# A change to a kernel

A Trainium2 kernel in raw Bass. Each change is traced through the code before it is run; then its result is given, and at the end why.

## The inputs

From the reference program:

~~~python
D_MODEL = 1024
BATCH = 1
SEQ = 256
DEPTH = 1
HEAD_DIM = 64
N_Q_HEADS = 8
N_KV_HEADS = 2
Q_PER_KV = N_Q_HEADS // N_KV_HEADS
ATTN_WIDTH = N_Q_HEADS * HEAD_DIM
KV_WIDTH = N_KV_HEADS * HEAD_DIM
WINDOW = 128
ATTN_BLOCK = WINDOW
ROPE_THETA = 10000.0
CONV_WIDTH = D_MODEL - ATTN_WIDTH
CONV_K = 3
IN_PROJ_WIDTH = ATTN_WIDTH + 2 * KV_WIDTH + 3 * CONV_WIDTH
SPLITS = (ATTN_WIDTH, ATTN_WIDTH + KV_WIDTH, ATTN_WIDTH + 2 * KV_WIDTH,
          ATTN_WIDTH + 2 * KV_WIDTH + CONV_WIDTH, ATTN_WIDTH + 2 * KV_WIDTH + 2 * CONV_WIDTH)
PEER_HEADS = 8
PEER_KEYS = 128
PEER_EXPERTS = PEER_KEYS * PEER_KEYS
PEER_TOPK = 16
PEER_QDIM = 256
PEER_HALF = PEER_QDIM // 2
PEER_CHUNK = 128
N_MOD = 6
EPS = 1e-6
NEG = -1e30
N_META = 16
S5_WIDTH = D_MODEL // 2
S5_GROUP = 16
S5_GROUPS = S5_WIDTH // S5_GROUP
S5_STATE = 64
DT_MIN = 1e-3
DT_MAX = 1e-1
M_HEADS = 4
M_DK = D_MODEL // 8
M_DV = D_MODEL // 4
M_QK_WIDTH = M_HEADS * M_DK
M_V_WIDTH = M_HEADS * M_DV
M_CHUNK = 64
def setup_inputs(seed=0):
    out = dict(first_inputs(seed))
    for name, value in second_inputs(seed + 1).items():
        if name != "x":
            out[name + "_2"] = value
    return out
def setup_inputs(seed=0):
    import zlib
    import numpy as np
    out = dict(_drawn_inputs(seed))
    spreads = {}
    factors = {'norm1_g': 6.857,
     'q_norm_g': 8.0,
     'k_norm_g': 8.0,
     'sinks': 64.0,
     'attn_out_g': 8.0,
     'conv_out_g': 8.0,
     'norm2_g': 8.0,
     'peer_wq': 3.906,
     'peer_subkeys': 3.933,
     'peer_u': 4.337,
     'peer_v': 3.873,
     'qk_conv_b_2': 8.0,
     's5_lambda_re_2': 64.0,
     's5_lambda_im_2': 58.248,
     's5_log_dt_2': 60.952,
     's5_b_re_2': 64.0,
     's5_b_im_2': 64.0,
     's5_c_re_2': 64.0,
     's5_c_im_2': 64.0,
     'm_norm_g_2': 7.803,
     'ln1_b_2': 2.681,
     'b_up_2': 4.607,
     'ln2_b_2': 2.759}
    for name, (base, spread) in spreads.items():
        noise = np.random.default_rng([zlib.crc32(name.encode()), seed]).standard_normal(out[name].shape)
        drawn = base * np.exp(spread * noise) if base else spread * noise
        out[name] = __import__('jax').numpy.asarray(drawn.astype(out[name].dtype))
    for name, factor in factors.items():
        out[name] = (out[name] * factor).astype(out[name].dtype)
    return out
~~~

## The kernel

This version passes the check below. Parts that the changes do not touch are left out, as marked.

~~~python
from contextlib import ExitStack
import math
import numpy as np
import concourse.bass as bass
from concourse import mybir
ALU = mybir.AluOpType
ACT = mybir.ActivationFunctionType
F32 = mybir.dt.float32
U32 = mybir.dt.uint32
I32 = mybir.dt.int32
X = mybir.AxisListType.X
P = 128
D = 1024
KD = D // P
SEQ = 256
TT = SEQ // P
META = 16
LEN = META + SEQ
# ... lines 19 to 21 left out
AW = NQ * HD
QKW = (NQ + NKV) * HD
# ... lines 24 to 29 left out
HEADS, KEYS, TOPK = 8, 128, 16
# ... lines 31 to 33 left out
SI = S5G * S5P // P
MH, DK, DV = 4, 128, 256
FF = 4 * D
ALPHA = 2.0 ** 0.25
LOWEST = -3.0e38
TWO_PI = 2.0 * math.pi
C1 = 6.28125
C2 = float(np.float32(np.round((TWO_PI - C1) * 2.0 ** 22) / 2.0 ** 22))
C3 = TWO_PI - C1 - C2
# ... lines 43 to 48 stand in the diff
NR = 8
ACC = 4
PACK = [("c", KD), ("conv_w", 3 * CT), ("conv_g", CT), ("b_uqk", 12), ("qk_w", 32), ("qk_b", 8),
# ... lines 52 to 59 left out
    def add(name, w, c, n, k0=0, kt=KD, gs=()):
# ... lines 61 to 68 left out
    for j, nm in enumerate(("cb", "cc", "cu")):
# ... lines 70 to 75 left out
    for nm, c in (("u", U0), ("q2", Q0), ("k2", K0)):
# ... lines 77 to 79 left out
    for nm, c in (("o2", O0), ("gs", GS0), ("gm", GM0)):
# ... lines 81 to 93 left out
CHUNKS, GROUPS = plan()
LAST_WQ = max(i for i, c in enumerate(CHUNKS) if c[0] == "wq")
GROUP_NO = {}
for _gs in GROUPS:
    for _g in _gs:
        GROUP_NO[_g] = len(GROUP_NO)
def build(nc, T, out):
    with ExitStack() as ctx:
        def sb(name, shape, dt=F32):
            return ctx.enter_context(nc.sbuf_tensor(name, shape, dt))
        def sem(name):
            return ctx.enter_context(nc.semaphore(name))
        def over(ap, axis, n):
            ap = ap.unsqueeze(axis)
            shape = list(ap.shape)
            shape[axis] = n
            return ap.broadcast_to(shape)
        ring = sb("weight_ring", [P, RING, CHUNK])
        xres = sb("xres", [P, TT, D])
        featT = sb("featT", [P, KD, LEN])
        hbuf = sb("hbuf", [P, TT, D])
        modr = sb("modr", [P, 6 * D])
        wk = sb("work", [P, 8704])
        G = sb("gathered", [P, GW * D])
# ... lines 118 to 125 left out
        zeros = sb("zeros", [P, P])
# ... lines 127 to 129 left out
        next_idx = sb("next_idx", [P, 2 * TOPK], U32)
        next_gate = sb("next_gate", [P, 2 * TOPK])
        bn = sb("bn", [P, TT, 2, 6])
        mv = sb("mean_var", [P, TT + 1, 2])
        stage = sb("stage", [P, 2, TOPK], U32)
# ... lines 135 to 139 left out
        w_if = sb("w_if", [P, KD, 2 * MH])
        b_if = sb("b_if", [MH, 2])
# ... lines 142 to 148 stand in the diff
            return pack[:, a:b]
        crep = G[:, 0:1024].rearrange("p (k m) -> p k m", k=KD)
        qkv = G[:, 1024:2560].rearrange("p (t n) -> p t n", t=TT)
        qkr = G[:, 2560:3840].rearrange("p (t n) -> p t n", t=TT)
        S = G[:, 3840:4864].rearrange("p (j k) -> p j k", j=QPK)
# ... lines 154 to 156 left out
        attn = G[:, 7168:8192].rearrange("p (t n) -> p t n", t=TT)
# ... lines 158 to 163 left out
        A1, A2, attn_g = vec[:, 0:D], vec[:, D:2 * D], vec[:, 2 * D:2 * D + AW]
        qg, kg = vec[:, 2560:2624], vec[:, 2624:2688]
        sinks = vec[:, 2688:2696]
        shift1, scale1, gate1, shift2, scale2, gate2 = (modr[:, D * i:D * (i + 1)] for i in range(6))
# ... lines 168 to 184 left out
        diag = modr[:, 0:D].rearrange("p (s n) -> p s n", s=8)
        peer_out = modr[:, D:2 * D]
# ... lines 187 to 193 left out
        turn_b = [mask[:, :, :].rearrange("p b (i n) -> p (b i) n", n=16),
                  rope_t[:, :, :, :].rearrange("p a t (i n) -> p (a t i) n", n=16)]
        turn_ang_a = wk[:, 2176:2720].rearrange("p (s i n) -> p s i n", s=2, i=SI)
        turn_ang_b = wk[:, 2720:3232].rearrange("p (s i n) -> p s i n", s=2, i=SI)
# ... lines 198 to 200 left out
        turn_a = modr[:, 5120:5664].rearrange("p (s i n) -> p s i n", s=2, i=SI)
# ... lines 202 to 204 left out
        gyT = modr[:, 0:1024].rearrange("p (m n) -> p m n", m=4)
        row_a = modr[0:MH, 2200:3016].rearrange("p (s n) -> p s n", s=3)
        vtok = G[:, 0:3072].rearrange("p (t n) -> p t n", t=3)
        otok = G[:, 3072:5120].rearrange("p (t n) -> p t n", t=TT)
        gs = G[:, 5120:7168].rearrange("p (t n) -> p t n", t=TT)
        gm = G[:, 7168:9216].rearrange("p (t n) -> p t n", t=TT)
# ... lines 211 to 215 left out
        PT = wk[:, 0:3072].rearrange("p (b h n) -> p b h n", b=3, h=MH)
        hm = wk[:, 3072:5120].rearrange("p (t n) -> p t n", t=TT)
        tmp2 = wk[:, 5120:7168].rearrange("p (t n) -> p t n", t=TT)
        ffT = wk[:, 0:8192].rearrange("p (k n) -> p k n", k=FF // P)
        m_norm, ln1_g, ln1_b = vec[:, 0:D], vec[:, D:2 * D], vec[:, 2 * D:3 * D]
# ... lines 221 to 224 left out
        bank_full = [sem(f"bank_full{i}") for i in range(ACC)]
        bank_free = [sem(f"bank_free{i}") for i in range(ACC)]
# ... lines 227 to 231 left out
        def flag(name):
            if name not in S_:
                S_[name] = sem(name)
            return S_[name]
        def group_wait(eng, name, i):
            g = GROUP_NO[(name, i)]
            eng.wait_ge(bank_full[g % ACC], g // ACC + 1)
        def bank_of(name, i):
            return psum[:, GROUP_NO[(name, i)] % ACC, :]
        def read_out(ins, name, i):
            ins.then_inc(bank_free[GROUP_NO[(name, i)] % ACC], 1)
        block = ctx.enter_context(nc.Block())
        ss, ms, sd, rs = (st[:, 2 * i:2 * i + 2] for i in range(4))
        mss, mms, msd, mrs = (st[0:META, 8 + i:9 + i] for i in range(4))
        qss, qrs = st[:, 12:32], st[:, 32:52]
        rmax, esink, den4 = st[:, 52:56], st[:, 56:60], st[:, 60:64]
        c_act = st[:, 64:72]
# ... lines 249 to 255 stand in the diff
        turns = []
        turns += [("h1", t, q) for t in range(TT) for q in range(2)]
# ... lines 258 to 268 left out
        for nm in ("hm", "mix", "hb"):
            turns += [(nm, t, q) for t in range(TT) for q in range(2)]
        turn_no = {u: n for n, u in enumerate(turns)}
        def turn_bank(*u):
            return psum[:, 4 + turn_no[u] % 2, :]
        def turn_wait(eng, *u):
            eng.wait_ge(turned, turn_no[u] + 1)
        def turn_read_wait(eng, *u):
            eng.wait_ge(turn_read, turn_no[u] + 1)
        def read_wait(eng, name, i):
            g = GROUP_NO[(name, i)]
            eng.wait_ge(bank_free[g % ACC], g // ACC + 1)
# ... lines 281 to 283 left out
        def _(sp):
            for c, (_, w, k0, kt, col, n) in enumerate(CHUNKS):
# ... lines 286 to 292 left out
                sp.dma_start(dst, src).then_inc(ring_full[c % RING], 16)
                if c == LAST_WQ + RING:
                    turn_read_wait(sp, "sc", TT - 1, 3)
                    for dst, name in ((ln0_g, "ln0_g_2"), (ln0_b, "ln0_b_2")):
                        sp.dma_start(dst, rowvec(name, 0, D)).then_inc(flag("in_ln0"), 16)
# ... lines 298 to 307 left out
        def _(pool):
# ... lines 309 to 366 left out
            pool.dma_start(ln2_b, rowvec("ln2_b_2", 0, D)).then_inc(flag("in_ln2"), 16)
        @block.tensor
        def _(pe):
# ... lines 370 to 374 left out
            def transpose_tile(name, t, src, rows_=P, ready=None):
                for q in range(2):
                    bank = begin_turn(name, t, q)
                    if ready and q == 0:
                        pe.wait_ge(*ready)
                    for j in range(4):
                        k = 4 * q + j
                        last = pe.transpose(bank[:, j * rows_:(j + 1) * rows_],
                                            src[:, k * P:(k + 1) * P], ident[0:rows_, 0:rows_])
                    last.then_inc(turned, 1)
            def next_chunk():
                c = used[0]
                used[0] += 1
                pe.wait_ge(ring_full[c % RING], 16 * (c // RING + 1))
                kt, n = CHUNKS[c][3], CHUNKS[c][5]
                return ring[:, c % RING, 0:kt * n].rearrange("p (k n) -> p k n", k=kt)
            def group(name, i, lhs, rhs, kt, m, n):
                g = GROUP_NO[(name, i)]
                if g >= ACC:
                    pe.wait_ge(bank_free[g % ACC], g // ACC)
# ... lines 395 to 397 left out
                last.then_inc(bank_full[g % ACC], 1)
            def by_token(name, i, t, w, src, n=512, col=0, kt=KD, base=0, m=P):
                group(name, i, lambda k: src[:, k, base + t * P:base + t * P + m],
                      lambda k: w[:, k, col:col + n], kt, m, n)
# ... lines 402 to 404 left out
            def ada(i):
                w = next_chunk()
                group("ada", i, lambda k: crep[:, k, :], lambda k: w[:, k, :], KD, P, 512)
            pe.wait_ge(flag("crep_ready"), 1)
# ... lines 409 to 423 stand in the diff
                    by_feature(nm, m, w, m, 0, SEQ)
            ada(4)
# ... lines 426 to 443 left out
            turn_read_wait(pe, "kT", 0, 0)
            unit = 0
            extra = [6, 7, 8, 9, 10, 11]
            for t in range(TT):
                nk = P * (t + 1)
                for s in range(NKV):
# ... lines 450 to 465 left out
                    turn_read_wait(pe, "P", t, 2 * s + t)
                    for j in range(QPK):
                        for b in range(t + 1):
                            last = pe.matmul(psum[:, 6, j * HD:(j + 1) * HD], pT[:, b, j, :],
                                             qkv[:, b, QKW + s * HD:QKW + (s + 1) * HD],
# ... lines 471 to 493 stand in the diff
                for t in range(TT):
                    bank = begin_turn("sc", t, b)
                    for j in range(4):
                        last = pe.matmul(bank[:, j * KEYS:(j + 1) * KEYS],
# ... lines 498 to 508 stand in the diff
                for par in range(2):
                    for k in range(TOPK):
                        at = 32 * par + TOPK + k
                        s = at % NR
# ... lines 513 to 540 stand in the diff
            pe.wait_ge(flag("in_if"), 32)
            for c in range(2):
# ... lines 543 to 554 left out
            def s5_in(q):
                read_wait(pe, "u", q)
                turn_read_wait(pe, "bd", 1, 0)
# ... lines 558 to 590 left out
            for t in range(TT):
                lo = META + t * P
# ... lines 593 to 606 left out
            for b in range(3):
                nr = META if b == 0 else P
                lo = 0 if b == 0 else META + (b - 1) * P
                for hh in range(2):
# ... lines 611 to 614 left out
                    for h in (2 * hh, 2 * hh + 1):
                        last = pe.matmul(psum[0:nr, 6 + n % 2, (h % 2) * SEQ:(h % 2 + 1) * SEQ],
                                         qkT[:, MH + h, lo:lo + nr], qkT[:, h, META:LEN],
# ... lines 618 to 623 stand in the diff
                return [(b, META if b == 0 else P) for b in range(t + 2)]
            bank = begin_turn("den", 0, 0)
# ... lines 626 to 633 left out
            for t in range(TT):
                for hh in range(2):
# ... lines 636 to 639 left out
                    for h in (2 * hh, 2 * hh + 1):
                        for b, nr in key_tiles(t):
                            last = pe.matmul(psum[:, 6 + n % 2, (h % 2) * DV:(h % 2 + 1) * DV],
                                             PT[0:nr, b, h, t * P:(t + 1) * P],
                                             vtok[0:nr, b, h * DV:(h + 1) * DV],
# ... lines 645 to 669 stand in the diff
            for n in range(8):
                w = next_chunk()
# ... lines 672 to 683 left out
        def _(act):
            def load(dst, src, name):
                act.dma_start(dst, src).then_inc(flag(name), 16)
# ... lines 687 to 696 left out
            def root(dst, src, n, eps, name):
                act.activation(dst, src, ACT.Sqrt, scale=1.0 / n, bias=eps).then_inc(flag(name), 1)
# ... lines 699 to 715 left out
            act.activation(rope_t[:, 0:2, :, :], rope_t[:, 0:2, :, :], ACT.Sin).then_inc(
                flag("rope_tab"), 1)
            def read_turn(dst, src, *u, func=None, **kw):
                turn_wait(act, *u)
                ins = act.activation(dst, src, func, **kw) if func else act.copy(dst, src)
                ins.then_inc(turn_read, 1)
            def to_features(name, t, lo, width=P):
                for q in range(2):
                    src = turn_bank(name, t, q)[:, 0:4 * width].rearrange("p (j n) -> p j n", j=4)
                    read_turn(featT[:, 4 * q:4 * q + 4, lo:lo + width], src, name, t, q)
# ... lines 726 to 749 left out
            for t in range(TT):
                nk = P * (t + 1)
                for s in range(NKV):
                    act.wait_ge(flag("S_shifted"), unit + 1)
                    act.activation(S[:, :, 0:nk], S[:, :, 0:nk], ACT.Exp)
                    act.activation(esink, esink, ACT.Exp).then_inc(flag("exp_done"), 1)
                    for b in range(t + 1):
# ... lines 757 to 764 stand in the diff
                read_turn(featT[:, 0:4, t * P:(t + 1) * P], src, "m", t, 0)
# ... lines 766 to 789 stand in the diff
                        flag("gel_ready"), 1)
                    if par == 0:
                        act.copy(stage[:, 1, :], next_idx[:, TOPK:2 * TOPK]).then_inc(flag("staged"), 1)
                    act.wait_ge(flag("wgt_ready"), h + (par + 1))
                    for k in range(TOPK):
                        act.wait_ge(flag("diag_free"), pair * 32 + (t * 128 + 16 * par + k + 1))
                        act.activation(diag[:, k % 8, :], ident[:, :], ACT.Copy,
                                       scale=wgt[:, k:k + 1]).then_inc(flag("diag_full"), 1)
# ... lines 798 to 803 stand in the diff
                act.activation(sd[0:rows_, t:t + 1], mv[0:rows_, at, 1:2], ACT.Sqrt,
                               bias=ln_eps_c[0:rows_, :]).then_inc(flag(name + "_sd"), 1)
            for t in range(TT):
                with act.Fori(0, 3) as pair:
                    expert_step(t, pair, True)
# ... lines 809 to 837 stand in the diff
            for c in range(2):
                read_turn(bdT[:, c, :, :], turn_bank("bd", c, 0).rearrange("p (q n) -> p q n", q=4),
                          "bd", c, 0)
            def s5_read(q):
                if q:
                    act.wait_ge(flag("state_ready"), q)
                for i in range(4):
                    for c in range(2):
                        act.wait_ge(flag("bu_full"), 8 * q + 2 * i + c + 1)
                        act.copy(s5t[6 + c][:, i, :], psum[:, 6 + c, 0:LEN]).then_inc(flag("bu_read"), 1)
            def gelu_y(q):
                act.wait_ge(flag("y_read"), q + 1)
                act.activation(gyT[:, q, :], gyT[:, q, :], ACT.Gelu_apprx_tanh).then_inc(
# ... lines 851 to 866 left out
            turn_read_wait(act, "if", 1, 0)
# ... lines 868 to 871 left out
            act.activation(row_a[:, 2, :], row_a[:, 2, :], ACT.Ln, bias=1.0).then_inc(flag("ln_done"), 1)
# ... lines 873 to 881 left out
            act.copy(gcol[:, MH:5 * MH], turn_bank("ga", 0, 0)[:, MH:5 * MH]).then_inc(turn_read, 1)
            act.drain()
            act.activation(enm, gcol[:, 3 * MH:5 * MH], ACT.Exp, scale=-1.0).then_inc(flag("enm"), 1)
# ... lines 885 to 887 left out
            act.activation(PT[:, 1, :, :], PT[:, 1, :, :], ACT.Exp)
            act.activation(PT[:, 2, :, P:SEQ], PT[:, 2, :, P:SEQ], ACT.Exp).then_inc(flag("E_exp"), 1)
# ... lines 890 to 911 stand in the diff
            for t in range(TT):
                ln_root(t, "l2")
        @block.vector
        def _(dve):
            def tt(o, a, b, op):
                return dve.tensor_tensor(o, a, b, op)
            def ts(o, a, s1, s2=None, op0=ALU.mult, op1=None):
                if op1 is None:
                    return dve.tensor_scalar(o, a, s1, None, op0)
                return dve.tensor_scalar(o, a, s1, s2, op0, op1)
            def stt(o, a, s, b, op0=ALU.mult, op1=ALU.add):
                return dve.scalar_tensor_tensor(out=o, in0=a, scalar=s, in1=b, op0=op0, op1=op1)
# ... lines 924 to 944 left out
            dve.tensor_copy(crep, over(c_act, 2, P)).then_inc(flag("crep_ready"), 1)
# ... lines 946 to 1044 left out
            for t in range(TT):
                nk = P * (t + 1)
                mk = mask[:, 1 - t:2, :].rearrange("p b k -> p (b k)")
                for s in range(NKV):
# ... lines 1049 to 1058 left out
                    tt(Sv, Sv, over(rmax, 2, nk), ALU.subtract).then_inc(flag("S_shifted"), 1)
# ... lines 1060 to 1069 left out
                    tt(attn[:, t, 256 * s:256 * s + 256].rearrange("p (j d) -> p j d", j=QPK),
                       psum[:, 6, 0:256].rearrange("p (j d) -> p j d", j=QPK),
# ... lines 1072 to 1078 stand in the diff
            for m in range(CT):
                last = stt(featT[:, CT + m, 0:SEQ], cy[:, m, :], pk("conv_g")[:, m:m + 1], css,
                           ALU.mult, ALU.mult)
            last.then_inc(flag("conv_merged"), 1)
# ... lines 1083 to 1094 stand in the diff
                    read_out(tt(part, bank_of("out1", i), gate1[:, 512 * n:512 * (n + 1)], ALU.mult),
                             "out1", i)
# ... lines 1097 to 1105 stand in the diff
            def top16(src, v, i_):
                n = range(len(src))
# ... lines 1108 to 1117 left out
            def route_values(m):
# ... lines 1119 to 1132 left out
                tt(top, top, over(rsm[:, 0:2], 2, TOPK), ALU.subtract).then_inc(flag("top_shifted"), 1)
            def route_numbers(m):
# ... lines 1135 to 1157 left out
                dve.drain().then_inc(flag("routed"), 1)
            def expert_step(t, pair, next_m=None, first_turn=None):
                for par in range(2):
                    for k in range(TOPK):
                        at = 32 * par + k
                        s = at % NR
                        dve.wait_ge(row_full[s], pair * (16 * USES) + (t * 4 * USES + at // NR + 1) * 16)
# ... lines 1165 to 1168 left out
                    dve.wait_ge(flag("gel_ready"), pair * 2 + (t * HEADS + par + 1))
# ... lines 1170 to 1178 left out
            turn_read_wait(dve, "sc", 0, 0)
            route_values(0)
# ... lines 1181 to 1202 stand in the diff
                with dve.Fori(0, 3) as pair:
                    expert_step(t, pair, pair + (4 * t + 1),
# ... lines 1205 to 1209 left out
                if t == 0:
                    dve.wait_ge(flag("in_ln0"), 48)
                    variance(xmeta, 0, "me", META, TT)
# ... lines 1213 to 1229 stand in the diff
            lre, lim = pk("lam_re"), pk("lam_im")
            dve.wait_ge(flag("s5_dt_exp"), 1)
# ... lines 1232 to 1236 left out
            reduce_angle(thc, th, s5k, ta, quarter=1).then_inc(flag("s5_args"), 1)
# ... lines 1238 to 1243 left out
            dve.wait_ge(flag("s5_tab"), 1)
# ... lines 1245 to 1320 left out
                def turn(re, im, sign):
                    o1, o2 = (ALU.add, ALU.subtract) if sign < 0 else (ALU.subtract, ALU.add)
                    tt(a, cos, re, ALU.mult)
                    tt(b, sin, im, ALU.mult)
                    dve.drain()
                    tt(s5t[4], a, b, o1)
                    dve.drain()
                    tt(a, cos, im, ALU.mult)
                    tt(b, sin, re, ALU.mult)
                    dve.drain()
                    last = tt(s5t[5], a, b, o2)
                    dve.drain()
                    return last
# ... lines 1334 to 1381 left out
            for b in range(3):
                nr, lo = (META, 0) if b == 0 else (P, (b - 1) * P)
# ... lines 1384 to 1394 left out
            for b in (1, 2):
                sl = PT[:, b, :, (b - 1) * P:b * P]
# ... lines 1397 to 1399 left out
            for b in range(3):
                nr, lo = (META, 0) if b == 0 else (P, (b - 1) * P)
                for hh in range(2):
                    dve.wait_ge(flag("st_full"), n + 1)
                    src = psum[0:nr, 6 + n % 2, :].rearrange("p (h n) -> p h n", h=2)[:, :, lo:SEQ]
                    dst = PT[0:nr, b, 2 * hh:2 * hh + 2, lo:SEQ]
# ... lines 1406 to 1411 stand in the diff
            tt(dens, dens, enm, ALU.max)
            dve.drain()
# ... lines 1414 to 1416 left out
            h4 = hm.rearrange("p t (h e) -> p t h e", h=MH)
            for t in range(TT):
                for hh in range(2):
                    dve.wait_ge(flag("num_full"), n + 1)
                    tt(h4[:, t, 2 * hh:2 * hh + 2, :],
# ... lines 1422 to 1476 stand in the diff
                for m in range(3):
# ... lines 1478 to 1491 stand in the diff
    from concourse.bass_utils import run_bass_kernel_spmd as _run
    A = {n: np.ascontiguousarray(a) for n, a in inputs.items()}
# ... lines 1494 to 1540 left out
~~~

## The check

Each version is built for the chip and then run in the instruction-level simulator with its race detector on. The run must end, and the outputs must be finite and agree with the reference within bounds. A version can fail by a data race, a semaphore race, a deadlock, NaN or inf, wrong values, a read of memory that it has not written, or a refusal by the build. The simulator fills memory that was never written with NaN and refuses most reads of bytes that still belong to an earlier tile.

## Change 1, to the kernel above

~~~diff
--- before.py
+++ after.py
@@ -43,6 +43,7 @@
 PI_IN = 3.1415925
 RING = 3
 CHUNK = 4096
+SUM_BANK = (6, 0)
 USES = 64 // 8
 GW = 12
 STEPS = 8
@@ -142,7 +143,7 @@
         s5_dt = sb("s5_log_dt", [P, SI])
         s5_mag = sb("s5_mag", [P, SI])
         s5_th = sb("s5_theta", [P, SI])
-        col2 = sb("mlstm_cols", [P, 68])
+        col2 = sb("mlstm_cols", [P, 52])
         psum = ctx.enter_context(nc.psum_tensor("psum", [P, 8, 512], F32))
         def pk(name):
             a, b = PACK_AT[name]
@@ -249,7 +250,9 @@
         eps_c, ln_eps_c = st[:, 72:73], st[:, 73:74]
         gcol = col2[:, 0:20]
         enm, dens, rden = col2[:, 20:28], col2[:, 28:36], col2[:, 36:44]
-        hsum, hvar, hrs = col2[:, 44:52], col2[:, 52:60], col2[:, 60:68]
+        hrs = col2[:, 44:52]
+        hbn = wk[:, 7168:7216].rearrange("p (a s) -> p a s", s=6)
+        hmv = wk[:, 7216:7232].rearrange("p (a s) -> p a s", s=2)
         css = wk[:, 3584:3840]
         dt_, lr, th, thk, thc, mag, cosv, sinv, lbr, lbi, fr, fi, n2, ta, tb, ts_ = (
             s5c[:, i, :] for i in range(16))
@@ -409,15 +412,46 @@
             pe.wait_ge(flag("consts"), 1)
             for i in range(4):
                 ada(i)
-            for t in range(TT):
-                transpose_tile("h1", t, hbuf[:, t, :], ready=(flag("h1_ready"), t + 1))
-            turn_read_wait(pe, "h1", TT - 1, 1)
-            w = next_chunk()
-            for t in range(TT):
-                by_token("q1", t, t, w, featT)
-            w = next_chunk()
-            for t in range(TT):
-                by_token("kv1", t, t, w, featT, n=256)
+            def tile_by_tile(name, src, ready, products, turn=None, before=None):
+                w = [next_chunk() for _ in products]
+                units = 1 if turn else 2
+                def tile(t):
+                    if turn:
+                        turn(t)
+                    else:
+                        transpose_tile(name, t, src[:, t, :], ready=(flag(ready), t + 1))
+                for t in range(TT):
+                    if t == 0:
+                        tile(0)
+                        if before:
+                            pe.wait_ge(flag(before), 1)
+                    turn_read_wait(pe, name, t, units - 1)
+                    for j, (nm, index, n) in enumerate(products):
+                        by_token(nm, index(t), t, w[j], featT, n=n)
+                        if t == 0 and j == 0:
+                            tile(1)
+            def two_chunks(nm):
+                return [(nm, lambda t: t, 512), (nm, lambda t: TT + t, 512)]
+            def first_chunk(name, ready, nm, base):
+                w = next_chunk()
+                transpose_tile(name, 0, hbuf[:, 0, :], ready=(flag(ready), 1))
+                turn_read_wait(pe, name, 0, 1)
+                for t in range(TT):
+                    lo, hi = (0 if t == 0 else base + P), base + (t + 1) * P
+                    for m in range(4):
+                        g = GROUP_NO[(nm, m)]
+                        if t == 0:
+                            pe.wait_ge(bank_free[g % ACC], g // ACC)
+                        for k in range(KD):
+                            last = pe.matmul(psum[:, g % ACC, lo:hi], w[:, k, m * P:(m + 1) * P],
+                                             featT[:, k, lo:hi], start=(k == 0), stop=(k == KD - 1))
+                        if t == 0 and m == 2:
+                            transpose_tile(name, 1, hbuf[:, 1, :], ready=(flag(ready), 2))
+                        if t:
+                            last.then_inc(bank_full[g % ACC], 1)
+                    if t == 0:
+                        turn_read_wait(pe, name, 1, 1)
+            tile_by_tile("h1", hbuf, "h1_ready", [("q1", lambda t: t, 512), ("kv1", lambda t: t, 256)])
             for nm in ("cb", "cc", "cu"):
                 w = next_chunk()
                 for m in range(4):
@@ -471,23 +505,15 @@
                                              start=(b == 0), stop=(b == t))
                     last.then_inc(flag("O_full"), 1)
                     unit += 1
-            pe.wait_ge(flag("attn_normed"), 1)
-            for t in range(TT):
+            def turn_attention(t):
                 bank = begin_turn("m", t, 0)
+                pe.wait_ge(flag("attn_normed"), t + 1)
                 for j in range(4):
                     last = pe.transpose(bank[:, j * P:(j + 1) * P], attn[:, t, j * P:(j + 1) * P],
                                         ident[:, :])
                 last.then_inc(turned, 1)
-            turn_read_wait(pe, "m", TT - 1, 0)
-            pe.wait_ge(flag("conv_merged"), 1)
-            for n in range(2):
-                w = next_chunk()
-                for t in range(TT):
-                    by_token("out1", TT * n + t, t, w, featT)
-            for t in range(TT):
-                transpose_tile("h2", t, hbuf[:, t, :], ready=(flag("h2_ready"), t + 1))
-            turn_read_wait(pe, "h2", TT - 1, 1)
-            pe.wait_ge(flag("in_sk"), 16)
+            tile_by_tile("m", None, None, two_chunks("out1"), turn=turn_attention,
+                         before="conv_merged")
             def score_step(b):
                 for a in range(4 * b, 4 * b + 4):
                     read_wait(pe, "wq", a)
@@ -498,11 +524,14 @@
                                          qpT[:, 4 * b + j, t * P:(t + 1) * P], skT[:, 4 * b + j, :],
                                          start=True, stop=True)
                     last.then_inc(turned, 1)
-            for n in range(4):
+            first_chunk("h2", "h2_ready", "wq", 0)
+            pe.wait_ge(flag("in_sk"), 16)
+            score_step(0)
+            for n in range(1, 4):
                 w = next_chunk()
                 for m in range(4):
                     by_feature("wq", 4 * n + m, w, m, 0, SEQ)
-                    if n and m == 0:
+                    if n > 1 and m == 0:
                         score_step(n - 1)
             score_step(3)
             def sum_step(t, pair):
@@ -513,28 +542,24 @@
                         pe.wait_ge(row_full[s], pair * (16 * USES) + (t * 4 * USES + at // NR + 1) * 16)
                         pe.wait_ge(flag("diag_full"), pair * 32 + (t * 128 + 16 * par + k + 1))
                         for half in range(2):
-                            mm = pe.matmul(psum[:, 6 + half, :], diag[:, k % 8, :],
+                            mm = pe.matmul(psum[:, SUM_BANK[t] + half, :], diag[:, k % 8, :],
                                            rows[:, s, 512 * half:512 * (half + 1)],
                                            start=False, stop=False)
                             mm.then_inc((flag("diag_free"), slot_free[s])[half], 1)
             def sum_zero(t, start):
                 for half in range(2):
-                    mm = pe.matmul(psum[:, 6 + half, :], zeros[:, :],
+                    mm = pe.matmul(psum[:, SUM_BANK[t] + half, :], zeros[:, :],
                                    hbuf[:, t, 512 * half:512 * (half + 1)], start=start, stop=not start)
                 return mm
             pe.sem_inc(flag("diag_free"), 7)
             for t in range(TT):
-                if t:
-                    pe.wait_ge(flag("peer_read"), t)
                 sum_zero(t, True)
                 with pe.Fori(0, 4) as pair:
                     sum_step(t, pair)
                 sum_zero(t, False).then_inc(flag("peer_summed"), 1)
             transpose_tile("meta", 0, xmeta, rows_=META, ready=(flag("meta_ready"), 1))
-            for t in range(TT):
-                transpose_tile("h0", t, hbuf[:, t, :], ready=(flag("h0_ready"), t + 1))
-            turn_read_wait(pe, "h0", TT - 1, 1)
-            for nm in ("u", "q2", "k2"):
+            first_chunk("h0", "h0_ready", "u", META)
+            for nm in ("q2", "k2"):
                 w = next_chunk()
                 for m in range(4):
                     by_feature(nm, m, w, m, 0, LEN)
@@ -618,6 +643,13 @@
                                          start=True, stop=True)
                     last.then_inc(flag("st_full"), 1)
                     n += 1
+            def glu(z):
+                w = next_chunk()
+                for n in range(2):
+                    for t in range(TT):
+                        by_token("glu", 4 * z + 2 * n + t, t, w, gyT, col=512 * n, kt=4)
+            pe.wait_ge(flag("gy_ready"), 4)
+            glu(0)
             pe.wait_ge(flag("PT_ready"), 1)
             pe.wait_ge(flag("v_ready"), 1)
             def key_tiles(t):
@@ -645,25 +677,11 @@
                                              start=(b == 0), stop=(b == t + 1))
                     last.then_inc(flag("num_full"), 1)
                     n += 1
-            pe.wait_ge(flag("gy_ready"), 4)
-            for z in range(2):
-                w = next_chunk()
-                for n in range(2):
-                    for t in range(TT):
-                        by_token("glu", 4 * z + 2 * n + t, t, w, gyT, col=512 * n, kt=4)
-            for nm, ready, prod in (("hm", "hm_ready", "mo"), ("mix", "mix_ready", "wo")):
-                src = hm if nm == "hm" else gs
-                for t in range(TT):
-                    transpose_tile(nm, t, src[:, t, :], ready=(flag(ready), 1))
-                turn_read_wait(pe, nm, TT - 1, 1)
-                for n in range(2):
-                    w = next_chunk()
-                    for t in range(TT):
-                        by_token(prod, TT * n + t, t, w, featT)
-            for t in range(TT):
-                transpose_tile("hb", t, hbuf[:, t, :], ready=(flag("hb_ready"), t + 1))
-            turn_read_wait(pe, "hb", TT - 1, 1)
-            for n in range(8):
+            glu(1)
+            tile_by_tile("hm", hm, "hm_ready", two_chunks("mo"))
+            tile_by_tile("mix", gs, "mix_ready", two_chunks("wo"))
+            first_chunk("hb", "hb_ready", "up", 0)
+            for n in range(1, 8):
                 w = next_chunk()
                 for m in range(4):
                     by_feature("up", 4 * n + m, w, m, 0, SEQ)
@@ -757,8 +775,7 @@
                         src = turn_bank("P", t, 2 * s + b).rearrange("p (j n) -> p j n", j=QPK)
                         read_turn(pT[:, b, :, :], src, "P", t, 2 * s + b)
                     unit += 1
-            act.wait_ge(flag("attn_done"), 1)
-            for t in range(TT):
+                act.wait_ge(flag("attn_done"), t + 1)
                 row_root(attn[:, t, :], t, junk_a[:, 0:AW], AW, "at_sd")
             for t in range(TT):
                 src = turn_bank("m", t, 0).rearrange("p (j n) -> p j n", j=4)
@@ -766,24 +783,28 @@
             for t in range(TT):
                 act.wait_ge(flag("x1_ready"), t + 1)
                 row_root(xres[:, t, :], t, junk_a, D, "n2_sd")
-            for t in range(TT):
                 to_features("h2", t, t * P)
             def read_scores(b):
                 for t in range(TT):
                     m = 4 * t + b
                     read_turn(sc[:, 512 * m:512 * (m + 1)], turn_bank("sc", t, b), "sc", t, b)
+            def stage_first(m):
+                act.wait_ge(flag("routed"), m + 1)
+                act.copy(stage[:, 0, :], next_idx[:, 0:TOPK]).then_inc(flag("staged"), 1)
             for a in range(HP):
                 read_group(qpT[:, a, :], "wq", a, n=SEQ)
-                if a and a % 4 == 0:
+                if a == 3:
+                    read_scores(0)
+                if a >= 8 and a % 4 == 0:
                     read_scores(a // 4 - 1)
-                if a == 11:
+                if a == 6:
                     act.wait_ge(flag("top_shifted"), 1)
                     act.activation(top, top, ACT.Exp).then_inc(flag("top_exp"), 1)
+                if a == 8:
+                    stage_first(0)
             read_scores(3)
             def expert_step(t, pair, more):
                 h = pair * 2 + t * HEADS
-                act.wait_ge(flag("routed"), pair + (4 * t + 1))
-                act.copy(stage[:, 0, :], next_idx[:, 0:TOPK]).then_inc(flag("staged"), 1)
                 for par in range(2):
                     act.wait_ge(flag("dots_ready"), h + (par + 1))
                     act.activation(gel[:, :], dots[:, :], ACT.Gelu_apprx_tanh).then_inc(
@@ -798,6 +819,8 @@
                     if par == 0 and more:
                         act.wait_ge(flag("top_shifted"), pair + (4 * t + 2))
                         act.activation(top, top, ACT.Exp).then_inc(flag("top_exp"), 1)
+                    if par == 1 and more:
+                        stage_first(pair + (4 * t + 1))
             def ln_root(t, name, rows_=P, at=None):
                 act.wait_ge(flag(name + "_var"), t + 1)
                 at = t if at is None else at
@@ -809,29 +832,31 @@
                 expert_step(t, 3, t + 1 < TT)
                 if t == 0:
                     ln_root(0, "me", META, TT)
+                    ln_root(0, "l0")
             to_features("meta", 0, 0, META)
-            for t in range(TT):
-                ln_root(t, "l0")
-            for t in range(TT):
-                to_features("h0", t, META + t * P)
+            to_features("h0", 0, META)
+            ln_root(1, "l0")
+            to_features("h0", 1, META + P)
             act.wait_ge(flag("s5_start"), 1)
             act.wait_ge(flag("in_dt"), 16)
             act.activation(dt_, s5_dt[:, :], ACT.Exp).then_inc(flag("s5_dt_exp"), 1)
             for m in range(4):
                 read_group(uT[:, m, :], "u", m, n=LEN, func=ACT.Identity, bias=pk("b_uqk")[:, m:m + 1])
+                if m == 1:
+                    act.wait_ge(flag("s5_args"), 1)
+                    act.activation(mag, lr, ACT.Exp)
+                    act.activation(cosv, thc, ACT.Sin)
+                    act.activation(sinv, thk, ACT.Sin).then_inc(flag("s5_tab"), 1)
             for j, nm in enumerate(("q2", "k2")):
                 for m in range(4):
                     read_group(qk_in[:, 4 * j + m, 3:3 + LEN], nm, m, n=LEN, func=ACT.Identity,
                                bias=pk("b_uqk")[:, 4 * (j + 1) + m:4 * (j + 1) + m + 1])
+                    if j == 0 and m == 3:
+                        act.wait_ge(flag("turn_args"), 1)
+                        act.activation(turn_a, turn_ang_a, ACT.Sin)
+                        act.activation(turn_b[0], turn_ang_b[:, 0, :, :], ACT.Sin)
+                        act.activation(turn_b[1], turn_ang_b[:, 1, :, :], ACT.Sin).then_inc(flag("turn_tab"), 1)
             act.wait_ge(flag("in_if"), 32)
-            act.wait_ge(flag("s5_args"), 1)
-            act.activation(mag, lr, ACT.Exp)
-            act.activation(cosv, thc, ACT.Sin)
-            act.activation(sinv, thk, ACT.Sin).then_inc(flag("s5_tab"), 1)
-            act.wait_ge(flag("turn_args"), 1)
-            act.activation(turn_a, turn_ang_a, ACT.Sin)
-            act.activation(turn_b[0], turn_ang_b[:, 0, :, :], ACT.Sin)
-            act.activation(turn_b[1], turn_ang_b[:, 1, :, :], ACT.Sin).then_inc(flag("turn_tab"), 1)
             for c in range(2):
                 read_turn(row_a[:, c, :], turn_bank("if", c, 0)[0:MH, 0:LEN], "if", c, 0,
                           func=ACT.Identity, bias=b_if[:, c:c + 1])
@@ -890,22 +915,25 @@
             for i, dst in enumerate((otok, gs, gm)):
                 act.wait_ge(flag("gate_biased"), i + 1)
                 act.activation(dst, dst, ACT.Sigmoid).then_inc(flag("gate_sig"), 1)
-            read_turn(dens, turn_bank("den", 0, 0)[:, 0:2 * MH], "den", 0, 0)
-            for z in range(2):
+            def read_glu(z):
                 for n in range(2):
                     for t in range(TT):
                         dst = (xres, tmp2)[z][:, t, 512 * n:512 * (n + 1)]
                         read_group(dst, "glu", 4 * z + 2 * n + t, func=(None, ACT.Sigmoid)[z])
+            read_glu(0)
+            read_turn(dens, turn_bank("den", 0, 0)[:, 0:2 * MH], "den", 0, 0)
+            for t in range(TT):
+                act.wait_ge(flag("hv_var"), t + 1)
+                act.activation(hrs[:, MH * t:MH * (t + 1)], hmv[:, MH * t:MH * (t + 1), 1], ACT.Sqrt,
+                               bias=ln_eps_c).then_inc(flag("hv_sd"), 1)
+            read_glu(1)
             act.drain().then_inc(flag("glu_read"), 1)
-            act.wait_ge(flag("hv_ready"), 1)
-            root(hrs, hvar, DV, ln_eps_c, "hv_sd")
             for t in range(TT):
                 to_features("hm", t, t * P)
             for t in range(TT):
                 to_features("mix", t, t * P)
             for t in range(TT):
                 ln_root(t, "l1")
-            for t in range(TT):
                 to_features("hb", t, t * P)
             for k in range(FF // P):
                 read_group(ffT[:, k, :], "up", k, n=SEQ, func=ACT.Relu, bias=pk("b_up")[:, k:k + 1])
@@ -1072,7 +1100,7 @@
                        over(den4, 2, HD), ALU.mult).then_inc(flag("O_read"), 1)
                     turn_read_wait(dve, "P", t, 2 * s + t)
                     unit += 1
-            dve.drain().then_inc(flag("attn_done"), 1)
+                dve.drain().then_inc(flag("attn_done"), 1)
             turn_read_wait(dve, "css", 0, 0)
             dve.reciprocal(css, css)
             dve.drain()
@@ -1083,12 +1111,11 @@
             dve.wait_ge(flag("in_vec2"), 32)
             for t in range(TT):
                 inverse_root("at", t)
-            for t in range(TT):
-                last = stt(attn[:, t, :], attn[:, t, :], rs[:, t:t + 1], attn_g, ALU.mult, ALU.mult)
-            last.then_inc(flag("attn_normed"), 1)
+                stt(attn[:, t, :], attn[:, t, :], rs[:, t:t + 1], attn_g, ALU.mult,
+                    ALU.mult).then_inc(flag("attn_normed"), 1)
             stt(A2, scale2, 1.0, A2, ALU.add, ALU.mult)
-            for n in range(2):
-                for t in range(TT):
+            for t in range(TT):
+                for n in range(2):
                     i = TT * n + t
                     group_wait(dve, "out1", i)
                     part = junk[:, 512 * (i % 2):512 * (i % 2 + 1)]
@@ -1097,9 +1124,8 @@
                     dve.drain()
                     sl = xres[:, t, 512 * n:512 * (n + 1)]
                     tt(sl, sl, part, ALU.add)
-                    if n:
-                        dve.drain().then_inc(flag("x1_ready"), 1)
-            for t in range(TT):
+                    dve.drain()
+                dve.engine_nop().then_inc(flag("x1_ready"), 1)
                 inverse_root("n2", t)
                 modulated(t, A2, shift2, "h2_ready")
             dve.drain()
@@ -1181,22 +1207,19 @@
             route_numbers(0)
             for s in range(NR):
                 dve.engine_nop().then_inc(slot_free[s], 1)
-            def two(t3):
-                return [t3[:, t, :] for t in range(TT)]
             def variance(src, t, name, rows_=P, at=None):
                 at = t if at is None else at
-                for half in range(2):
-                    dve.bn_stats(bn[0:rows_, t, half, :], src[:, 512 * half:512 * (half + 1)])
+                if src is not None:
+                    for half in range(2):
+                        dve.bn_stats(bn[0:rows_, t, half, :], src[:, 512 * half:512 * (half + 1)])
                 dve.drain()
                 dve.bn_aggr(mv[0:rows_, at, :], bn[0:rows_, t, :, :]).then_inc(flag(name + "_var"), 1)
             def normalise(dst, src, t, g, b, name, ready=None, rows_=P, at=None):
                 at = t if at is None else at
+                dve.drain()
+                stt(dst, src, mv[0:rows_, at, 0:1], g, ALU.subtract, ALU.mult)
                 inverse_root(name, t, rows_)
-                ts(dst, src, mv[0:rows_, at, 0:1], rs[0:rows_, t:t + 1], ALU.subtract, ALU.mult)
-                dve.drain()
-                tt(dst, dst, g, ALU.mult)
-                dve.drain()
-                last = tt(dst, dst, b, ALU.add)
+                last = stt(dst, dst, rs[0:rows_, t:t + 1], b)
                 if ready:
                     last.then_inc(flag(ready), 1)
             for t in range(TT):
@@ -1213,17 +1236,14 @@
                 dve.wait_ge(flag("peer_summed"), t + 1)
                 for half in range(2):
                     sl = slice(512 * half, 512 * (half + 1))
-                    last = tt(peer_out[:, sl], psum[:, 6 + half, :], gate2[:, sl], ALU.mult)
-                last.then_inc(flag("peer_read"), 1)
+                    tt(peer_out[:, sl], psum[:, SUM_BANK[t] + half, :], gate2[:, sl], ALU.mult)
                 dve.drain()
                 tt(xres[:, t, :], xres[:, t, :], peer_out, ALU.add)
                 dve.drain()
                 if t == 0:
                     normalise(xmeta, xmeta, 0, ln0_g[0:META, :], ln0_b[0:META, :], "me",
                               "meta_ready", META, TT)
-                    variance(xres[:, 0, :], 0, "l0")
-            variance(xres[:, 1, :], 1, "l0")
-            for t in range(TT):
+                variance(xres[:, t, :], t, "l0")
                 normalise(hbuf[:, t, :], xres[:, t, :], t, ln0_g, ln0_b, "l0", "h0_ready")
             dve.memset(qk_in[:, :, 0:3], 0.0)
             dve.drain().then_inc(flag("s5_start"), 1)
@@ -1406,6 +1426,9 @@
                     stt(dst, src, DK ** -0.5, dst, ALU.mult, ALU.mult).then_inc(flag("st_read"), 1)
                     n += 1
             dve.drain().then_inc(flag("PT_ready"), 1)
+            dve.wait_ge(flag("in_ln1"), 48)
+            dve.wait_ge(flag("gate_sig"), 1)
+            tt(otok, otok, over(m_norm, 1, TT), ALU.mult)
             turn_read_wait(dve, "den", 0, 0)
             stt(dens, dens, -1.0, dens, ALU.mult, ALU.max)
             dve.drain()
@@ -1422,55 +1445,52 @@
                        psum[:, 6 + n % 2, :].rearrange("p (h e) -> p h e", h=2),
                        over(rden[:, MH * t + 2 * hh:MH * t + 2 * hh + 2], 2, DV),
                        ALU.mult).then_inc(flag("num_read"), 1)
+                    dve.drain()
+                    for h in (2 * hh, 2 * hh + 1):
+                        dve.bn_stats(hbn[:, MH * t + h, :], h4[:, t, h, :])
                     n += 1
-            dve.drain()
-            hf = hm.rearrange("p t (h e) -> p (t h) e", h=MH)
-            dve.tensor_reduce(hsum, hf, X, ALU.add)
-            dve.drain()
-            ts(hsum, hsum, -1.0 / DV)
-            dve.drain()
-            tt(hf, hf, over(hsum, 2, DV), ALU.add)
-            dve.drain()
-            sq = PT.rearrange("p b h n -> p (b h n)")[:, 0:2048].rearrange("p (a e) -> p a e", e=DV)
-            tt(sq, hf, hf, ALU.mult)
-            dve.drain()
-            dve.tensor_reduce(hvar, sq, X, ALU.add)
-            dve.drain()
-            dve.engine_nop().then_inc(flag("hv_ready"), 1)
-            dve.wait_ge(flag("hv_sd"), 1)
-            dve.reciprocal(hrs, hrs)
-            dve.drain()
-            tt(hf, hf, over(hrs, 2, DV), ALU.mult)
-            dve.drain()
-            dve.wait_ge(flag("in_ln1"), 48)
+                dve.drain()
+                for h in range(MH):
+                    dve.bn_aggr(hmv[:, MH * t + h, :], hbn[:, MH * t + h:MH * t + h + 1, :])
+                dve.drain().then_inc(flag("hv_var"), 1)
+            for t in range(TT):
+                dve.wait_ge(flag("hv_sd"), t + 1)
+                dve.reciprocal(hrs[:, MH * t:MH * (t + 1)], hrs[:, MH * t:MH * (t + 1)])
+                dve.drain()
+                for h in range(MH):
+                    i = MH * t + h
+                    ts(h4[:, t, h, :], h4[:, t, h, :], hmv[:, i, 0:1], hrs[:, i:i + 1], ALU.subtract,
+                       ALU.mult)
+                dve.drain()
+                tt(hm[:, t, :], hm[:, t, :], otok[:, t, :], ALU.mult).then_inc(flag("hm_ready"), 1)
             dve.wait_ge(flag("gate_sig"), 3)
-            tt(hm, hm, over(m_norm, 1, TT), ALU.mult)
-            dve.drain()
-            tt(hm, hm, otok, ALU.mult).then_inc(flag("hm_ready"), 1)
             dve.wait_ge(flag("glu_read"), 1)
-            tt(gs, gs, xres[:, :, :], ALU.mult)
-            dve.drain()
-            tt(gs, gs, tmp2, ALU.mult)
-            dve.drain()
-            for n in range(2):
-                for t in range(TT):
+            for t in range(TT):
+                tt(gs[:, t, :], gs[:, t, :], xres[:, t, :], ALU.mult)
+            dve.drain()
+            for t in range(TT):
+                tt(gs[:, t, :], gs[:, t, :], tmp2[:, t, :], ALU.mult)
+            for t in range(TT):
+                for n in range(2):
                     i = TT * n + t
                     sl = slice(512 * n, 512 * (n + 1))
                     group_wait(dve, "mo", i)
                     read_out(tt(gm[:, t, sl], gm[:, t, sl], bank_of("mo", i), ALU.mult), "mo", i)
-            dve.drain()
-            tt(gs, gs, gm, ALU.add).then_inc(flag("mix_ready"), 1)
-            def residual(src, t, sl):
-                return stt(xres[:, t, sl], hbuf[:, t, sl], ALPHA, src)
-            for n in range(2):
-                for t in range(TT):
+                    dve.drain()
+                    tt(gs[:, t, sl], gs[:, t, sl], gm[:, t, sl], ALU.add)
+                dve.drain().then_inc(flag("mix_ready"), 1)
+            def residual(src, t, half):
+                sl = slice(512 * half, 512 * (half + 1))
+                last = stt(xres[:, t, sl], hbuf[:, t, sl], ALPHA, src)
+                dve.drain()
+                dve.bn_stats(bn[:, t, half, :], xres[:, t, sl])
+                return last
+            for t in range(TT):
+                for n in range(2):
                     i = TT * n + t
                     group_wait(dve, "wo", i)
-                    read_out(residual(bank_of("wo", i), t, slice(512 * n, 512 * (n + 1))), "wo", i)
-                    if n:
-                        dve.drain()
-                        variance(xres[:, t, :], t, "l1")
-            for t in range(TT):
+                    read_out(residual(bank_of("wo", i), t, n), "wo", i)
+                variance(None, t, "l1")
                 normalise(hbuf[:, t, :], xres[:, t, :], t, ln1_g, ln1_b, "l1", "hb_ready")
             for n in range(8):
                 read_wait(dve, "up", 4 * n + 3)
@@ -1478,14 +1498,12 @@
                     read_wait(dve, "up", 4 * n + m)
                 sl = ffT[:, 4 * n:4 * n + 4, :]
                 tt(sl, sl, sl, ALU.mult).then_inc(flag("ff_ready"), 1)
+            dve.wait_ge(flag("in_ln2"), 32)
             for t in range(TT):
                 dve.wait_ge(*((flag("down_first"), 1) if t == 0 else (flag("down_used"), 8)))
                 for half in range(2):
-                    residual(psum[:, 4 + 2 * t + half, :], t, slice(512 * half, 512 * (half + 1)))
-                dve.drain()
-                variance(xres[:, t, :], t, "l2")
-            dve.wait_ge(flag("in_ln2"), 32)
-            for t in range(TT):
+                    residual(psum[:, 4 + 2 * t + half, :], t, half)
+                variance(None, t, "l2")
                 normalise(fin[:, t, :], xres[:, t, :], t, ln2_g, ln2_b, "l2", "fin_ready")
 def kernel(**inputs):
     import concourse.bacc as _bacc
~~~

### Trace

1. The hunks, in order.
   - `SUM_BANK = (6, 0)` is new. `col2` shrinks from 68 to 52 columns. `hrs` moves to 44:52, and `hbn`, `hmv` are placed in `wk` 7168:7232.
   - PE gains `tile_by_tile` and `first_chunk`. h1/q1/kv1 and m/out1 run tile by tile; h2/wq chunk 0 goes through `first_chunk`, and `score_step(0)` is earlier.
   - PE expert sums use banks `SUM_BANK[t] + half`, the `peer_read` wait is removed, and h0/u uses `first_chunk` with base META.
   - PE tail: `glu(0)` is earlier, and hm, mix and hb go per tile or through `first_chunk`.
   - ACT: `attn_done` per t, h2 per t, scores and `stage_first` moved, `l0` split, sine tables earlier, glu reads split, `hv_sd` per t.
   - DVE: `attn_done`, `attn_normed`, `x1_ready` per t. `variance` and `normalise` are rewritten, and l0 is done inside the t loop. `bn_stats` is used for heads, with mix, residual, l1 and l2 per tile.

2. `col2`: `gcol` 0:20, `enm` 20:28, `dens` 28:36, `rden` 36:44, `hrs` 44:52. The last column is 52, which fits. `hbn` has 48 columns as 8x6 and `hmv` 16 as 8x2. They end at 7232, inside 8704 and above `tmp2`, which ends at 7168. The sizes agree.

3. `tile_by_tile("h1", ...)`. Can the second tile's features overwrite operands still in use? Tile 0 is turned and read, then q1(0) is issued, tile 1 is turned, and kv1(0) follows. ACT writes `featT` columns 128:256 while kv1(0) reads columns 0:128. These are disjoint, and q1(1) follows `turn_read_wait(pe, name, 1, 1)`. It closes there.

4. m and out1. Products run in index order 0, 2, 1, 3 over four groups, so four different banks. DVE now reads t outer: i = 0, 2, 1, 3. `attn_done` reaches 1 then 2, and ACT waits for `t + 1`. `attn_normed` likewise reaches 1 then 2 against PE's `t + 1`. `before="conv_merged"` is waited on after tile 0's turn, before the first product. Two chunks held at once fit in three ring slots. No cycle shows.

5. h2. ACT waits `x1_ready` 1, does `row_root`, then `to_features("h2", 0)`. PE issues h2 turns after every out1 matmul, so `featT` overwrites follow the reads through PE order and `turned`. For t = 0, `first_chunk` writes columns 0:128 of four banks after `bank_free`. For t = 1 it writes 128:256 and increments `bank_full` once per group. By the Trainium skill's PSUM page, a later `first_mm` clears only bits, not data, and the tile 0 sums are already complete. Values hold.

6. Scores. PE issues `score_step(0)` after chunk 0. ACT reads wq 0 to 3, then `read_scores(0)` at a == 3. With n = 2, PE issues group 8 and then `score_step(1)`; ACT reads group 8 and then `read_scores(1)`. At n = 3 the pair is group 12 and step 2. The orders match. `stage_first(0)` at a == 8 needs `routed` 1, which DVE gives from the first scores alone.

7. `stage_first(pair + (4 * t + 1))` waits `pair + 4t + 2`. The old next step waited `(pair + 1) + (4t + 1)`, the same number, right after the same diag loop. At t = 0, pair 3, it waits 5, matching the old t = 1 start. The count agrees.

8. Sums. t = 0 uses banks 6, 7 and t = 1 uses banks 0, 1. Are banks 0 and 1 free before `sum_zero(1, True)`? `score_step(3)` does `read_wait(pe, "wq", a)` for a = 12 to 15, so the last group in each accumulator bank has been read. Without `peer_read`, t = 1 does not touch banks 6, 7 while DVE reads them. The start of the t = 1 sum is safe.

9. The end of the t = 1 sum. DVE does `dve.wait_ge(flag("peer_summed"), t + 1)`, here 2, then `tt(peer_out[:, sl], psum[:, SUM_BANK[t] + half, :], gate2[:, sl], ALU.mult)`, reading banks 0 and 1. What stops PE from writing those banks next?
   - PE's next work is `transpose_tile("meta", ...)`, ready on `meta_ready` 1. DVE gives that in the t == 0 branch.
   - Then `first_chunk("h0", "h0_ready", "u", META)` turns tile 0 with `ready=(flag(ready), 1)`. `normalise(hbuf[:, t, :], ..., "h0_ready")` now sits inside the t loop, so the value 1 is reached at t = 0, before DVE even starts the t = 1 experts.
   - `turn_read_wait(pe, name, 0, 1)` needs ACT's `to_features("h0", 0, META)`. ACT runs it after its last `expert_step` and the meta reads. Its `ln_root(1, "l0")`, which would depend on DVE's t = 1 work, comes after that. This adds no edge from the bank 0/1 reads.

10. PE then waits `bank_free[g % ACC] >= g // ACC`. That semaphore counts group reads, and the expert sum read no longer signals anything: `last.then_inc(flag("peer_read"), 1)` is gone and `read_out` is not used. The wq readers already supplied the counts. So PE starts `pe.matmul(psum[:, g % ACC, 0:144], ...)`.

11. Which banks? u's four groups are consecutive, so m = 0, 1, 2 cover three of the four banks, whatever the offset. Counting 12 ada, 2 q1, 2 kv1, 12 conv, 4 out1 and 16 wq gives 48, so u 0 is bank 0 and u 1 is bank 1. Only after m == 2 does `transpose_tile(name, 1, ..., ready=(flag(ready), 2))` wait for `h0_ready` 2, the first thing that follows DVE's t = 1 reads. Writes to banks 0 and 1 come earlier.

12. Could another route order them? The u chunk's `ring_full` rests on weight slots; the printed SP lines add only a wait on "sc" at another chunk. The lines at 286 to 292 are left out, and nothing printed in DVE after the t = 1 sum feeds them. `begin_turn`'s body is also left out; its turns live in banks 4 and 5 and are read by ACT here. In the old code `turn_read_wait(pe, "h0", TT - 1, 1)` preceded u and carried `h0_ready` 2. That edge is lost. The Trainium skill's overview states that engines synchronize only through semaphores, and its PSUM page makes a TensorE write beside a VectorE read of one bank and quadrant a collision. Timing may keep them apart, since several turns lie between, but no order exists.

13. Later places, briefly. `hv_var`, `hv_sd`, `hm_ready` and `mix_ready` each count to 2 against waits of `t + 1`. `glu(0)` has its ACT reader before `den`, matching PE. `normalise` computes (x - mean) * g, then times rs plus b, the same value. hb's `first_chunk` follows reads signalled through `bank_free`.

14. Ranking: the only fault found is the unordered pair on banks 0 and 1, DVE's expert sum read against PE's u matmuls for m = 0 and 1. It is unordered on every schedule, and it precedes the tail changes. The forecast is a data race reported by the detector.

Verdict before the run: it fails with a data race (chance of passing: 7 in 100).

### Result

The version failed with a data race.

~~~text
PsumBankConflict: PSUM bank conflict (core 0): PE WRITE(psum) and the earlier DVE READ(psum) both use PSUM bank 0, partitions 0-31, and nothing orders them: the earlier instruction is DVE instruction #1084 and engine PE is only synchronized with DVE instructions through #1083.
Prior Instruction I-5267 : DVE TensorTensor wait:S[peer_summed]>=2 out=[dt.float32@modr_set+1024:[[6144, 128], [1, 512]]] in=[dt.float32@psum_set:[[4096, 128], [1, 512]], dt.float32@modr_set+5120:[[6144, 128], [1, 512]]] op=AluOpType.mult 
Current Instruction I-2130 :  PE Matmult wait:S[bank_free0]>=12 out=[dt.float32@psum_set:[[4096, 128], [1, 144]]] in=[dt.float32@featT_set:[[2176, 128], [1, 144]], dt.float32@weight_ring_set+8192:[[12288, 128], [1, 128]]] start_tensor_calc=True stop_tensor_calc=False tile_size=(128, 128) tile_position=(0, 0) 
~~~

## Trying a fix

Steps 9 to 12 found this: DVE instruction #1084 is the t = 1 `peer_out` read of bank 0, and the PE Matmult waiting `bank_free0` >= 12 is u 0. Restoring `peer_read`, awaited at 2 before u, orders banks 0 and 1 while the expert sums stay overlapped.

~~~diff
--- before.py
+++ after.py
@@ -559,4 +559,5 @@
                 sum_zero(t, False).then_inc(flag("peer_summed"), 1)
             transpose_tile("meta", 0, xmeta, rows_=META, ready=(flag("meta_ready"), 1))
+            pe.wait_ge(flag("peer_read"), TT)
             first_chunk("h0", "h0_ready", "u", META)
             for nm in ("q2", "k2"):
@@ -1237,5 +1238,6 @@
                 for half in range(2):
                     sl = slice(512 * half, 512 * (half + 1))
-                    tt(peer_out[:, sl], psum[:, SUM_BANK[t] + half, :], gate2[:, sl], ALU.mult)
+                    last = tt(peer_out[:, sl], psum[:, SUM_BANK[t] + half, :], gate2[:, sl], ALU.mult)
+                last.then_inc(flag("peer_read"), 1)
                 dve.drain()
                 tt(xres[:, t, :], xres[:, t, :], peer_out, ALU.add)
~~~

The increment sits on the second half's read, so a count of 2 covers both halves of both sums. PE has already given `peer_summed` 2 when it waits, and DVE needs nothing later from PE for that read, so no cycle arises. The main risk is a second fault in the reordered tail, such as the earlier `in_ln1` wait, whose loads are left out. A pass is more likely than not. Chance of passing: 77 in 100.

The patched version passed the check.

The run confirms that `peer_read` at 2 orders the t = 1 expert-sum read before the u matmuls; the patched version was not run on a chip. The patch cures the fault and keeps the change. It gives up one overlap: the turn of h0 tile 0, which does not touch banks 0 and 1, now waits too. A wait inside `first_chunk`, after that turn and only in the h0 call, would keep it. The forecast's doubt about the `in_ln1` loads was a guess at left-out lines.

## Why change 1 failed

The deciding rule is from the Trainium skill's PSUM page: accesses of two engines to one bank and quadrant need an order between them. There an overlap raises `PSUM_COLLISION` and corrupts reads. The race is real on a chip, though how often the two would overlap is not run. Before the change both sums used banks 6 and 7, and u also waited for the turns of both h0 tiles.

The trace in hindsight. The forecast was right. Steps 9 to 12 decided it, and the message confirms step 11's bank for u 0. Step 11's group order rested on the left-out plan and step 12 on left-out SP and `begin_turn` lines; the result settles both for this pair. The lost edge in step 12 was not the only protection, another being that the sums and u used different banks. Bank 1 has the same exposure by the code, but the message names only bank 0; in the patched version the one wait stands before the u matmuls of both banks.

To carry over. When a sum is moved into a bank of a rotating pool, check that its last read is ordered before that bank's next writer, because a free count raised only by the pool's own readers does not cover it. Check this again where a wait for both tiles is split into one per tile.
